# A change to a kernel

A Trainium2 kernel in Tile. Each change is traced through the code before it is run; then its result is given, and at the end why.

## The inputs

From the reference program:

~~~python
D_MODEL = 1024
BATCH = 1
SEQ = 512
DEPTH = 2
N_MIXERS = 3
N_SSD_LAYERS = (DEPTH + 2) // N_MIXERS
N_S5_LAYERS = (DEPTH + 1) // N_MIXERS
N_DSA_LAYERS = DEPTH // N_MIXERS
NORM_EPS = 1e-6
FFN_DIM = 2816
SSD_INNER = 2 * D_MODEL
SSD_HEAD_DIM = 64
SSD_HEADS = SSD_INNER // SSD_HEAD_DIM
SSD_GROUPS = 8
SSD_HEADS_PER_GROUP = SSD_HEADS // SSD_GROUPS
SSD_STATE = 128
SSD_CONV = 4
SSD_CONV_DIM = SSD_INNER + 2 * SSD_GROUPS * SSD_STATE
SSD_PROJ = SSD_INNER + SSD_CONV_DIM + SSD_HEADS
SCAN_CHUNK_MAX = 256
S5_GROUP_WIDTH = 16
S5_GROUPS = D_MODEL // S5_GROUP_WIDTH
S5_STATE = 64
ATTN_HEADS = 16
ATTN_HEAD_DIM = D_MODEL // ATTN_HEADS
IDX_HEADS = 8
IDX_DIM = 64
TOPK_MAX = 256
QUERY_BLOCK = 128
ROPE_THETA = 10000.0
DSA_Q = ATTN_HEADS * ATTN_HEAD_DIM
DSA_PROJ = DSA_SPLITS[-1] + IDX_HEADS
kernel_name = "hybrid_ssd_s5_dsa_macaron"
~~~

The reference program's inputs, by name, type and shape:

~~~text
x: float32 [1, 512, 1024]
ffn1_norm: float32 [2, 1024]
ffn1_w_in: float32 [2, 1024, 5632]
ffn1_w_out: float32 [2, 2816, 1024]
mix_norm: float32 [2, 1024]
ffn2_norm: float32 [2, 1024]
ffn2_w_in: float32 [2, 1024, 5632]
ffn2_w_out: float32 [2, 2816, 1024]
ssd_in_proj: float32 [1, 1024, 6176]
ssd_conv_w: float32 [1, 4, 4096]
ssd_conv_b: float32 [1, 4096]
ssd_dt_bias: float32 [1, 32]
ssd_a_log: float32 [1, 32]
ssd_d: float32 [1, 32]
ssd_gate_norm: float32 [1, 2048]
ssd_out_proj: float32 [1, 2048, 1024]
s5_b_re: float32 [1, 64, 64, 16]
s5_b_im: float32 [1, 64, 64, 16]
s5_c_re: float32 [1, 64, 16, 64]
s5_c_im: float32 [1, 64, 16, 64]
s5_lam_re: float32 [1, 64, 64]
s5_lam_im: float32 [1, 64, 64]
s5_log_step: float32 [1, 64]
s5_d: float32 [1, 1024]
s5_glu_w: float32 [1, 1024, 2048]
s5_glu_b: float32 [1, 2048]
dsa_in_proj: float32 [0, 1024, 1736]
dsa_out_proj: float32 [0, 1024, 1024]
final_norm: float32 [1024]
~~~

## The kernel

This version passes the check below. Parts that the changes do not touch are left out, as marked.

~~~python
import math
from contextlib import ExitStack
import concourse.bass as bass
import concourse.tile as tile
from concourse import mybir
from concourse.masks import make_identity
from concourse._compat import with_exitstack
F32 = mybir.dt.float32
F32R = mybir.dt.float32r
I32 = mybir.dt.int32
AF = mybir.ActivationFunctionType
OP = mybir.AluOpType
AX = mybir.AxisListType
T = 512
D = 1024
KD = 8
FF = 2816
FT = 22
# ... lines 19 to 22 left out
MAN = {mybir.EngineType.PE}
STAGES = ["f1_0", "ssd", "f2_0", "f1_1", "s5", "f2_1"]
@with_exitstack
def trunk_kernel(ctx, tc, x, ffn1_norm, ffn1_w_in, ffn1_w_out, mix_norm, ffn2_norm, ffn2_w_in, ffn2_w_out,
# ... lines 27 to 30 left out
    V, S, G, PE = nc.vector, nc.scalar, nc.gpsimd, nc.tensor
    const = ctx.enter_context(tc.tile_pool(name="const", bufs=1))
    wpool = ctx.enter_context(tc.tile_pool(name="wpool", bufs=3))
    hpool = ctx.enter_context(tc.tile_pool(name="hpool", bufs=8))
    work = ctx.enter_context(tc.tile_pool(name="work", bufs=2))
    psum = ctx.enter_context(tc.tile_pool(name="psum", bufs=4, space=bass.MemoryType.PSUM))
    dram = ctx.enter_context(tc.tile_pool(name="dram", bufs=1, space=bass.MemoryType.DRAM))
    def mm_ps():
        return psum.tile([128, 512], F32, tag="mm", name="mm", bufs=4)
    def aux_ps():
        return psum.tile([128, 512], F32, tag="aux", name="aux", bufs=4)
    def paced(dst, src):
        tc.keep_in_program_order(nc.sync.dma_start(dst, src))
    def rows_ap(src, r0, n, w=128):
        return bass.AP(tensor=src.tensor, offset=src.offset + r0 * w, ap=[[w, n], [1, w]])
# ... lines 46 to 56 left out
    xT = [const.tile([128, T], F32, name=f"xT{d}") for d in range(KD)]
    pre_es, xin_es = ExitStack(), ExitStack()
    pre = pre_es.enter_context(tc.tile_pool(name="pre0", bufs=2))
    xin = xin_es.enter_context(tc.tile_pool(name="xin", bufs=1))
    xt4 = xin.tile([128, 4, D], F32, name="xt4")
    def x_in(j, eng):
        js = slice(j * 256, j * 256 + 256)
        tc.keep_in_program_order(eng.dma_start(xt4[:, :, js], x[0].rearrange("(t p) d -> p t d", p=128)[:, :, js]))
    vrow = [xin.tile([n, 128], F32, name=f"vrow{i}") for i, n in enumerate((104, 128, 18, 16))]
    cols = [const.tile([128, v.shape[0]], F32, name=f"cols{i}") for i, v in enumerate(vrow)]
    C = {"f1": (3, 0), "cw": (1, 0), "sd": (2, 0), "dtb": (2, 16), "al": (2, 17)}
    def cols_of(i):
        n = vrow[i].shape[0]
        p = aux_ps()
        PE.transpose(p[:, :n], vrow[i], ident[0:n, 0:n])
# ... lines 72 to 76 left out
    for nm, src, n in (("mix", mix_norm, 16), ("f2", ffn2_norm, 16), ("fin", final_norm, 8),
                       ("gn", ssd_gate_norm, 16), ("cb", ssd_conv_b, 32), ("gb", s5_glu_b, 16)):
        G.dma_start(vrow[0][r:r + n], rows_ap(src, 0, n))
        C[nm] = (0, r)
        r += n
    G.dma_start(vrow[1], rows_ap(ssd_conv_w, 0, 128))
    sdr = xin.tile([16, 2], F32, name="sdr")
    G.dma_start(sdr, rows_ap(ssd_d, 0, 16, 2))
    for i, src in enumerate((ssd_dt_bias, ssd_a_log)):
        G.dma_start(vrow[2][16 + i:17 + i].rearrange("a (q h) -> a q h", q=4),
                    bass.AP(tensor=src.tensor, offset=src.offset, ap=[[32, 1], [0, 4], [1, 32]]))
# ... lines 88 to 91 left out
    def col(nm, j=0, n=1):
        i, r0 = C[nm]
        return cols[i][:, r0 + j:r0 + j + n]
    def both(*fs):
        return lambda: [f() for f in fs]
    def newton_rsqrt(ps4, n, scale):
        v = work.tile([128, 16], F32, name="nw_v")[:, :n]
        hv = work.tile([128, 16], F32, name="nw_h")[:, :n]
        y = work.tile([128, 16], F32, name="nw_y")[:, :n]
        a = work.tile([128, 16], F32, name="nw_a")[:, :n]
        V.tensor_scalar(v, ps4, scale, EPS, op0=OP.mult, op1=OP.add)
        V.tensor_scalar(hv, v, -0.5, None, op0=OP.mult)
        V.tensor_scalar(a.bitcast(I32), v.bitcast(I32), 1, None, op0=OP.logical_shift_right)
        V.tensor_scalar(y.bitcast(I32), a.bitcast(I32), -1, 0x5f3759df, op0=OP.mult, op1=OP.add)
        for _ in range(3):
# ... lines 107 to 110 left out
    def compact_sum(accs, p=None, first=True, last=True):
        p = p or aux_ps()
        for i, acc in enumerate(accs):
            for c in range(4):
                for q in range(4):
                    PE.matmul(p[q * 32:(q + 1) * 32, c:c + 1], acc[:, c * 128 + q * 32:c * 128 + q * 32 + 32],
                              ones[:, 0:1], start=first and i == 0 and c == 0, stop=last and i == len(accs) - 1,
                              skip_group_check=True)
        return p
    def bcast_rows(y4):
        p = aux_ps()
        for c in range(4):
            PE.transpose(p[:, c * 128:(c + 1) * 128], y4[:, c:c + 1].to_broadcast([128, 128]), ident)
        return p
    class Prep:
        def __init__(self, kind, gain, sink=None):
            self.kind, self.gain, self.sink = kind, gain, sink
            self.H, self.L = [None] * KD, [None] * KD
            self.acc = None
            self.later = []
        def square(self, d):
            sq = work.tile([128, T], F32, name="sq")
            S.activation(sq, xT[d], AF.Square)
            if d == 0:
                self.acc = work.tile([128, T], F32, name="acc", bufs=1)
                V.tensor_copy(self.acc, sq)
            elif d < KD - 1:
                V.tensor_tensor(self.acc, self.acc, sq, op=OP.add)
            else:
                self.sq = sq
        def take(self, d):
            g = col(self.gain[0], self.gain[1] + d)
            if self.kind == "hilo":
                h = hpool.tile([128, T], F32R, name="hH")
                S.activation(h, xT[d], AF.Copy, scale=g)
                lo = hpool.tile([128, T], F32R, name="hL")
                V.scalar_tensor_tensor(lo, xT[d], g, h.bitcast(F32), op0=OP.mult, op1=OP.subtract)
                self.H[d], self.L[d] = h, lo
                self.square(d)
            else:
                self.square(d)
                self.later.append(self.sink(d, g))
        def sums(self):
            self.ps = compact_sum([self.acc, self.sq])
        def flush(self):
            while self.later:
                self.later.pop(0)()
# ... lines 158 to 164 stand in the diff
        i = (eng or nc.sync).dma_start(st, src.rearrange("(k p) c -> p k c", p=128))
        return st, i
    def load_w(src, kt, eng=None):
        return split_w(fetch_w(src, kt, eng)[0], kt)
    def split_w(st, kt):
        hi = wpool.tile([128, KD, 128], F32R, name="whi", bufs=3)[:, :kt]
        S.copy(hi, st)
        lo = wpool.tile([128, KD, 128], F32R, name="wlo", bufs=3)[:, :kt]
        V.tensor_tensor(lo, st, hi.bitcast(F32), op=OP.subtract)
        return hi, lo
    def proj(ps, w, H, L, first=True, last=True):
        hi, lo = w
        n = len(H)
        for k in range(n):
            PE.matmul(ps, hi[:, k], H[k], start=first and k == 0, stop=False)
            PE.matmul(ps, hi[:, k], L[k], start=False, stop=False)
            PE.matmul(ps, lo[:, k], H[k], start=False, stop=last and k == n - 1)
    def ffn(pr, w_in, w_out, nxt, fill=(), ready=(), done=(), pad=0):
        fill, ready, done = list(fill), list(ready), list(done)
        def pop():
            if fill:
                fill.pop(0)()
        with tc.tile_pool(name="ffn", bufs=2) as fp:
            if pad:
                fp.tile([128, pad // 4], F32, name="pad", bufs=1)
            for a, b in PARTS:
                AH, AL = [], []
                for f in range(a, b):
                    if done:
                        pg, pu = done.pop(0)
                    else:
                        pg, pu = mm_ps(), mm_ps()
                        wg = ready.pop(0) if ready else load_w(w_in[:, f * 128:(f + 1) * 128], KD)
                        proj(pg, wg, pr.H, pr.L)
                        if f == 0:
                            pr.sums()
                        wu = ready.pop(0) if ready else load_w(w_in[:, FF + f * 128:FF + (f + 1) * 128], KD)
                        proj(pu, wu, pr.H, pr.L)
                        if f == 0:
                            pr.finish()
                    gt = fp.tile([128, T], F32, name="gt")
                    V.tensor_tensor(gt, pg, pr.rbc, op=OP.mult)
                    S.activation(gt, gt, AF.Silu)
                    up = fp.tile([128, T], F32, name="up")
                    V.tensor_tensor(up, pu, pr.rbc, op=OP.mult)
                    V.tensor_tensor(up, up, gt, op=OP.mult)
                    ah = fp.tile([128, T], F32R, name="ah", bufs=8)
                    S.copy(ah, up)
                    al = fp.tile([128, T], F32R, name="al", bufs=8)
                    V.tensor_tensor(al, up, ah.bitcast(F32), op=OP.subtract)
                    AH.append(ah)
                    AL.append(al)
                    pop()
                for d in range(KD):
                    po = mm_ps()
                    proj(po, load_w(w_out[a * 128:b * 128, d * 128:(d + 1) * 128], b - a), AH, AL)
                    V.scalar_tensor_tensor(xT[d], po, 0.5, xT[d], op0=OP.mult, op1=OP.add)
                    if b == FT:
                        nxt.flush()
                        nxt.take(d)
                    pop()
            while fill:
                fill.pop(0)()
        nxt.flush()
# ... lines 229 to 234 stand in the diff
            sc = es.enter_context(tc.tile_pool(name="ssdc", bufs=1))
            sp = es.enter_context(tc.tile_pool(name="ssd", bufs=2))
            sp.tile([128, 24], F32, name="pad", bufs=1)
            def dec2():
                m = sp.tile([128, 2, T], F32, name="dec")
                return m[:, 0], m[:, 1]
            wd = wpool.tile([128, KD, 128], F32, name="wst", bufs=4)
            nc.sync.dma_start(wd[:, :, 0:32], w_in[:, 6144:6176].rearrange("(k p) c -> p k c", p=128))
            for q in range(1, 4):
                G.tensor_copy(wd[:, :, q * 32:(q + 1) * 32], wd[:, :, 0:32])
            pd = mm_ps()
            proj(pd, split_w(wd, KD), pr.H, pr.L)
            pr.sums()
            pf = mm_ps()
            proj(pf, load_w(w_in[:, 4096:4224], KD), pr.H, pr.L)
            pr.finish()
            v = sp.tile([128, T], F32, name="y")
            V.tensor_tensor(v, pd, pr.rbc, op=OP.mult)
            V.tensor_scalar(v, v, col("dtb"), None, op0=OP.add)
            ax, ex = dec2()
            V.scalar_tensor_tensor(ax, v, -1.0, v, op0=OP.mult, op1=OP.max)
            S.activation(ex, ax, AF.Exp, scale=-1.0)
            w1 = sp.tile([128, T], F32, name="cv")
            V.tensor_scalar(w1, ex, 1.0, None, op0=OP.add)
            ln = sp.tile([128, T], F32, name="y")
            S.activation(ln, w1, AF.Ln)
            rw, dt = dec2()
            S.activation(rw, ln, AF.Exp, scale=-1.0)
            V.scalar_tensor_tensor(w1, w1, -1.0, ex, op0=OP.add, op1=OP.subtract)
            V.tensor_tensor(w1, w1, rw, op=OP.mult)
            V.scalar_tensor_tensor(dt, v, 0.0, ln, op0=OP.max, op1=OP.add)
            V.tensor_tensor(dt, dt, w1, op=OP.subtract)
            acol = sc.tile([128, 1], F32, name="acol")
            S.activation(acol, col("al"), AF.Exp)
            V.tensor_scalar(acol, acol, -1.0, None, op0=OP.mult)
# ... lines 270 to 291 left out
            def cs_rows(dst, h, parts):
                n = dst.shape[-1]
                G.dma_start(dst, bass.AP(tensor=d_cs.tensor, offset=d_cs.offset + h * T + T - n,
                                         ap=[[0, parts]] + [[T, k] for k in dst.shape[1:-1]] + [[1, n]]))
# ... lines 296 to 299 left out
            def dt_tok():
                ptk = aux_ps()
                for c in range(4):
                    PE.transpose(ptk[:, c * 128:(c + 1) * 128], pack[:, c * 128:(c + 1) * 128], ident)
                V.tensor_copy(tok.rearrange("p a b -> p (a b)"), ptk)
                pds = aux_ps()
                PE.matmul(pds[:, :128], ones[0:32], dd.rearrange("p a b -> p (a b)"), start=True, stop=True)
                V.tensor_copy(decS.rearrange("p a b -> p (a b)"), pds[:, :128])
            def conv(ct):
                c0 = 2048 + ct * 128
                p = pf
                if ct != 16:
                    p = mm_ps()
                    proj(p, load_w(w_in[:, c0:c0 + 128], KD), pr.H, pr.L)
                raws.append(raws.pop(0))
                raw = raws[0]
                V.tensor_tensor(raw[:, 4:], p, pr.rbc, op=OP.mult)
                cv = sp.tile([128, T], F32, name="cv")
                S.activation(cv, raw[:, 1:T + 1], AF.Copy, scale=col("cw", ct))
                for j in range(1, 4):
                    V.scalar_tensor_tensor(cv, raw[:, 1 + j:T + 1 + j], col("cw", j * 32 + ct), cv, op0=OP.mult,
                                           op1=OP.add)
                return cv
            def silu(cv, ct, nm):
                o = sp.tile([128, T], F32, name=nm)
                S.activation(o, cv, AF.Silu, bias=col("cb", ct))
                return o
            raws = [sc.tile([128, T + 4], F32, name=f"raw{i}") for i in range(2)]
            for raw in raws:
# ... lines 329 to 331 left out
            def pop():
                if pend:
                    pend.pop(0)()
            def out_rows(a, b, last=False):
                for d in range(KD):
                    po = mm_ps()
                    proj(po, load_w(w_out[a * 128:b * 128, d * 128:(d + 1) * 128], b - a), YH[a:b], YL[a:b])
                    V.tensor_tensor(xT[d], po, xT[d], op=OP.add)
                    if last:
                        nxt.take(d)
                    pop()
            def gate(ct, nm):
                p = mm_ps()
                proj(p, load_w(w_in[:, ct * 128:(ct + 1) * 128], KD), pr.H, pr.L)
                z = sp.tile([128, T], F32, name="cv")
                V.tensor_tensor(z, p, pr.rbc, op=OP.mult)
                sz = sp.tile([128, T], F32, name=nm)
                S.activation(sz, z, AF.Silu)
                return sz
            def scan(g, BT, CT, XS, SZ):
                st = {}
                def head():
                    pcb = aux_ps()
                    for c in range(4):
                        s = slice(c * 128, (c + 1) * 128)
                        PE.matmul(pcb[:, s], BT[:, s], CT[:, s], start=True, stop=True)
                    st["cb"] = sp.tile([128, T], F32, name="cb", bufs=1)
                    S.copy(st["cb"], pcb)
                    dtx = sp.tile([128, 4, 256], F32, name="dtx", bufs=1)
                    wx = sp.tile([128, 3, 256], F32, name="wx", bufs=1)
                    for c2 in range(2):
                        px = aux_ps()
                        for c in range(2):
                            for e in range(2):
                                PE.transpose(px[:, c * 256 + e * 128:c * 256 + e * 128 + 128],
                                             XS[e][:, (2 * c2 + c) * 128:(2 * c2 + c + 1) * 128], ident)
                        pv = px.rearrange("p (c h k) -> p c h k", c=2, h=4)
                        for dst, o in ((wx, 64), (dtx, 0)):
                            n = min(2, dst.shape[1] - 2 * c2)
                            V.tensor_tensor(dst[:, 2 * c2:2 * c2 + n].rearrange("p c (h k) -> p c h k", h=4), pv[:, :n],
                                            tok[:, 2 * c2:2 * c2 + n, o + 4 * g:o + 4 * g + 4][:, :, :, None]
                                            .to_broadcast([128, n, 4, 64]), op=OP.mult)
                    pbt = aux_ps()
                    for c in range(3):
                        s = slice(c * 128, (c + 1) * 128)
                        PE.transpose(pbt[:, s], BT[:, s], ident)
                    btok = sp.tile([128, 384], F32, name="btok", bufs=1)
                    S.copy(btok, pbt[:, :384])
                    st["dtx"], st["wx"], st["bt"] = dtx, wx, btok
                def states():
                    SS = [None] * 4
                    pst = [aux_ps() for _ in range(2)]
# ... lines 384 to 422 left out
                def outp(e):
# ... lines 424 to 431 left out
                    for c in range(4):
                        for hh in range(2):
                            s = slice(c * 128, (c + 1) * 128)
                            k0 = (2 * e + hh) * 64
# ... lines 436 to 457 left out
                def sums():
                    with tc.high_priority(4000):
                        norm()
# ... lines 461 to 464 left out
            fin = []
            for g in range(NG):
                BT = silu(conv(16 + g), 16 + g, "BT")
                pop()
                CT = silu(conv(24 + g), 24 + g, "CT")
                pop()
                XS, SZ = [], []
# ... lines 472 to 480 left out
                head, pend, last = scan(g, BT, CT, XS, SZ)
# ... lines 482 to 485 left out
                fin = [last]
# ... lines 487 to 493 left out
    s5 = {}
    def s5_setup(pp, part):
        if part == 0:
            s5["H"] = dram.tile([128, 64, 128], F32, name="d_H")
            s5["P"] = dram.tile([128, 64, 256], F32, name="d_P")
            s5["t"] = [dram.tile([128, 2, 8, 64], F32, name=f"d_t{i}") for i in range(8)]
            s5["dT"] = const.tile([16, 64], F32, name="p_dT")
        d_H, d_P, d_t = s5["H"], s5["P"], s5["t"]
        st = {}
        def sm(nm, n=64):
# ... lines 504 to 525 left out
            G.dma_start(st["step"], bass.AP(tensor=s5_log_step.tensor, offset=s5_log_step.offset,
                                               ap=[[0, 128], [1, 64]]))
# ... lines 528 to 579 left out
        def lam():
            lr, li, step = st["lr"], st["li"], st["step"]
            expf(step, step)
            yield
            a, th, n, s, sh, c = sm("a"), sm("th"), sm("n"), sm("s"), sm("sh"), sm("c")
# ... lines 585 to 650 left out
            for nm, e in (("ER", ER), ("EI", EI)):
                st[nm] = pp.tile([128, 64, 8], F32, name="p_r" + nm, bufs=1)
# ... lines 653 to 657 left out
            s5["rho"] = const.tile([128, 64], F32, name="rho")
# ... lines 659 to 753 left out
        def save(names):
            for nm in names:
                s5[nm] = dram.tile(list(st[nm].shape), F32, name="d_" + nm)
# ... lines 757 to 780 left out
    def s5_sink(d, g):
        hp = s5["up"].tile([128, 8, 64], F32, name="s5u")
        S.activation(hp.rearrange("p q k -> p k q"), xT[d].rearrange("p (k q) -> p k q", q=8), AF.Copy, scale=g)
        if "u" not in s5:
            s5["u"] = [dram.tile([128, 8, 64], F32, name=f"d_u{i}") for i in range(KD)]
# ... lines 786 to 790 left out
    def in_ops(i):
        if i not in s5_in:
            sp = s5["op"]
            U = sp.tile([128, 8, 64], F32, name="U", bufs=4)
            H = sp.tile([128, 8, 128], F32, name="opH", bufs=2)
            nc.sync.dma_start(H, s5["H"][:, gs8(i)])
            nc.sync.dma_start(U, s5["u"][i].rearrange("(g c) q k -> (c q) g k", c=16))
            tb = sp.tile([128, 2, 8, 64], F32, name="tb", bufs=3)
            nc.sync.dma_start(tb, s5["t"][i])
            s5_in[i] = U, H, tb
        return s5_in[i]
    def out_ops(i, h):
        if (i, h) not in s5_out:
            P_ = s5["op"].tile([128, 4, 256], F32, name="opP", bufs=5)
            nc.sync.dma_start(P_, s5["P"][:, i * 8 + h * 4:i * 8 + h * 4 + 4])
# ... lines 806 to 809 left out
    def glu_cols(j):
        c0 = (j % 2) * D + (j // 2) * 128
        return s5_glu_w[0, :, c0:c0 + 128]
    def res_w(j):
        st = wpool.tile([128, KD, 128], F32, name="wst", bufs=4)
        nc.sync.dma_start(st, glu_cols(j).rearrange("(k p) c -> p k c", p=128))
        hi = [hpool.tile([128, 4, 128], F32R, tag="hH", name="hH") for _ in range(2)]
        lo = [hpool.tile([128, 4, 128], F32R, tag="hL", name="hL") for _ in range(2)]
        for i in range(2):
            S.copy(hi[i], st[:, 4 * i:4 * i + 4])
            V.tensor_tensor(lo[i], st[:, 4 * i:4 * i + 4], hi[i].bitcast(F32), op=OP.subtract)
        res[j] = (hi, lo)
    def s5_stage(pr, nxt):
        with ExitStack() as es:
            sp = es.enter_context(tc.tile_pool(name="s5", bufs=2))
            rm = s5["op"].tile([128, 4, 16], F32, name="rm", bufs=1)
            V.tensor_tensor(rm, kmask[:, None, :].to_broadcast([128, 4, 16]),
                            pr.y4[:, :, None].to_broadcast([128, 4, 16]), op=OP.mult)
            p = aux_ps()
            PE.matmul(p[:, 0:64], qsel, rm.rearrange("p a b -> p (a b)"), start=True, stop=True)
            rL = s5["op"].tile([128, 64], F32, name="rL", bufs=1)
            V.tensor_copy(rL, p[:, 0:64])
            GH, GL = [None] * KD, [None] * KD
            def scan(i):
                U, W, tb = in_ops(i)
                V.tensor_tensor(U, U, rL[:, None, :].to_broadcast([128, 8, 64]), op=OP.mult)
                rh = sp.tile([128, 8, 64], F32, name="rh", bufs=1)
                G.memset(rh[:, :, 0:1], 0.0)
                G.tensor_copy(rh[:, :, 1:], s5["rho"][:, gs8(i)][:, :, None].to_broadcast([128, 8, 63]))
                pb = aux_ps()
                for g in range(8):
                    s = slice(g * 64, g * 64 + 64)
                    for hf in range(2):
                        m = slice(hf * 64, hf * 64 + 64)
                        PE.matmul(pb[m, s], W[:, g, m], U[:, g], start=True, stop=True)
                z1 = sp.tile([128, T], F32, name="z1", bufs=1)
                z2 = sp.tile([128, 8, 64], F32, name="z2")
                S.copy(fl(z2)[0:64], pb[64:128])
                S.copy(fl(z2)[64:128], pb[0:64])
# ... lines 849 to 855 left out
                G.memset(v1[:, :, 0:1], 0.0)
                S.copy(v2[0:64, :, 1:64], z[64:128, :, 0:63])
                S.copy(v2[64:128, :, 1:64], z[0:64, :, 0:63])
                V.tensor_tensor(v1[:, :, 1:64], z[:, :, 0:63], tb[:, 0, :, 0:63], op=OP.mult)
                V.tensor_tensor(v2[:, :, 1:64], v2[:, :, 1:64], tb[:, 1, :, 0:63], op=OP.mult)
                V.tensor_tensor(v1[:, :, 1:64], v1[:, :, 1:64], v2[:, :, 1:64], op=OP.subtract)
                return U, v1
            def mix(i, ins, gy):
                for h in range(2):
                    py = aux_ps()
                    for w, first in ((128, True), (0, False)):
                        for g in range(4):
                            for e in range(2):
                                PE.matmul(py[e * 64:e * 64 + 64, g * 128:g * 128 + 128], ins[e][0 if first else 1][:, h * 4 + g],
                                          out_ops(i + e, h)[:, g, w:w + 128], start=first and g == 0,
                                          stop=not first and g == 3, skip_group_check=True)
                    S.activation(gy[:, :, h * 4:h * 4 + 4].rearrange("p q g c -> p g q c"),
                                 py.rearrange("p (g q c) -> p g q c", g=4, q=8), AF.Gelu_apprx_tanh)
            def channels(i, gy):
# ... lines 875 to 877 left out
                for h in range(2):
                    pt = aux_ps()
                    for q in range(4):
                        PE.transpose(pt[:, q * 128:q * 128 + 128], gy[:, h * 4 + q].rearrange("p g c -> p (g c)"), ident)
                    pv = pt.rearrange("p (q e k) -> p q e k", q=4, e=2)
                    for e in range(2):
                        gh, gl = [t_[i + e][:, h * 256:h * 256 + 256].rearrange("p (q k) -> p q k", q=4) for t_ in (GH, GL)]
                        S.copy(gh, pv[:, :, e])
                        V.tensor_tensor(gl, pv[:, :, e], gh.bitcast(F32), op=OP.subtract)
            rps = [mm_ps() for _ in range(2 * NR)]
            def glu_k(i):
                for j in range(2 * NR):
                    hi, lo = res[j]
                    proj(rps[j], (hi[i // 4][:, i % 4:i % 4 + 1], lo[i // 4][:, i % 4:i % 4 + 1]), GH[i:i + 1],
                         GL[i:i + 1], first=i == 0, last=i == KD - 1)
            def glu_out(d, pv, pg):
                sg = sp.tile([128, T], F32, tag="z2", name="sg")
                S.activation(sg, pg, AF.Sigmoid, bias=col("gb", 8 + d))
                V.scalar_tensor_tensor(sg, pv, col("gb", d), sg, op0=OP.add, op1=OP.mult)
                xv = xT[d].rearrange("p (k q) -> p q k", q=8)
                V.tensor_tensor(xv, xv, sg.rearrange("p (q k) -> p q k", q=8), op=OP.add)
                nxt.take(d)
            ins = {}
            for i in range(0, KD + 2, 2):
                if i < KD:
# ... lines 903 to 905 left out
                    mix(i - 2, ins[i - 2], gy)
                if i >= 4:
                    glu_k(i - 4)
                    glu_k(i - 3)
                if i:
                    channels(i - 2, gy)
            p0, w0 = aux_ps(), load_w(glu_cols(2 * NR), KD, eng=G)
            n0 = KD - 2
            proj(p0, [w_[:, :n0] for w_ in w0], GH[:n0], GL[:n0], last=False)
            for i in (KD - 2, KD - 1):
                glu_k(i)
            proj(p0, [w_[:, n0:] for w_ in w0], GH[n0:], GL[n0:], first=False)
            for d in range(NR):
                glu_out(d, rps[2 * d], rps[2 * d + 1])
            for d in range(NR, KD):
                pp = []
                for j in (2 * d, 2 * d + 1):
                    if j == 2 * NR:
                        pp.append(p0)
                        continue
                    pp.append(aux_ps() if d in (2, 3) else mm_ps())
                    proj(pp[-1], load_w(glu_cols(j), KD, eng=G), GH, GL)
                glu_out(d, *pp)
    fin = {}
    def fin_sink(d, g):
        if "o" not in fin:
            fin["o"] = fin["p"].tile([128, 4, D], F32, name="fo", bufs=1)
        xg = fin["p"].tile([128, T], F32, name="xg")
        S.activation(xg, xT[d], AF.Copy, scale=g)
        def rows():
            p = aux_ps()
            for t in range(4):
                PE.transpose(p[:, t * 128:(t + 1) * 128], xg[:, t * 128:(t + 1) * 128], ident)
            V.tensor_copy(fin["o"][:, :, d * 128:(d + 1) * 128], p.rearrange("p (t c) -> p t c", t=4))
        return rows
# ... lines 941 to 947 stand in the diff
        if st == "s5":
            s5["op"] = op_es.enter_context(tc.tile_pool(name="s5op", bufs=2))
            s5["up"] = up_es.enter_context(tc.tile_pool(name="s5u", bufs=2))
            return Prep("s5", ("mix", 8), s5_sink)
        L = int(st[-1])
        return Prep("hilo", (st[:2], 8 * L))
    stages = list(STAGES)
    stages.append(None)
    prep = prep_for(stages[0])
    pre0 = s5_setup(pre, 0)
    wq = []
    def first_w(j, eng):
        c0 = (j % 2) * FF + (j // 2) * 128
        st_, ins = fetch_w(ffn1_w_in[0][:, c0:c0 + 128], KD, eng)
        tc.keep_in_program_order(ins)
        wq.append(st_)
    first_w(0, nc.sync)
    x_in(1, nc.sync)
    first_w(1, nc.sync)
    x_in(2, nc.sync)
    x_in(3, nc.sync)
    first_w(2, nc.sync)
    first_w(3, nc.sync)
    done = [(mm_ps(), mm_ps()) for _ in range(2)]
    with tc.manual_schedule(engines={mybir.EngineType.Activation, mybir.EngineType.DVE, mybir.EngineType.PE}):
        xps, w = {}, {}
        def turn(d):
            xps[d] = aux_ps()
            for t in range(4):
                PE.transpose(xps[d][:, t * 128:(t + 1) * 128], xt4[:, t, d * 128:(d + 1) * 128], ident)
        def split_x(d):
            p, g = xps[d], col(prep.gain[0], prep.gain[1] + d)
            prep.H[d] = hpool.tile([128, T], F32R, name="hH")
            S.activation(prep.H[d], p, AF.Copy, scale=g)
            prep.L[d] = hpool.tile([128, T], F32R, name="hL")
            V.scalar_tensor_tensor(prep.L[d], p, g, prep.H[d].bitcast(F32), op0=OP.mult, op1=OP.subtract)
        def part(i, j, k, n=1):
            proj(done[i][j], [w_[:, k:k + n] for w_ in w[2 * i + j]], prep.H[k:k + n], prep.L[k:k + n], first=k == 0,
                 last=k + n == KD)
        S.activation(warm, ones[:, 0:1], AF.Copy, scale=ones[:, 0:1])
        cols_of(3)
        def keep_x(d):
            if d % 2:
                S.copy(xT[d], xps[d])
            else:
                V.tensor_copy(xT[d], xps[d])
# ... lines 994 to 999 left out
        w[0] = split_w(wq[0], KD)
# ... lines 1001 to 1005 left out
        part(0, 0, 0, 2)
        w[1] = split_w(wq[1], KD)
        part(0, 0, 2, 2)
# ... lines 1009 to 1011 left out
        part(0, 1, 0, 4)
# ... lines 1013 to 1015 left out
        w[2] = split_w(wq[2], KD)
        part(0, 0, 4, 2)
        part(0, 1, 4, 2)
        part(0, 0, 6, 2)
        for d in range(KD - 1):
            prep.square(d)
        w[3] = split_w(wq[3], KD)
        part(0, 1, 6, 2)
        part(1, 0, 0, KD)
        prep.square(KD - 1)
        prep.sums()
        part(1, 1, 0, 4)
        prep.finish()
        part(1, 1, 4, 4)
        first_w(4, nc.sync)
        ready = [split_w(wq[4], KD)]
        late_cols()
    xin_es.close()
    ffns = [s for s in stages[:-1] if s[0] == "f"]
    s5_pre = []
    if "s5" in stages:
        before = [s for s in stages[:stages.index("s5")] if s[0] == "f"]
        s5_pre = before[-3:-1]
    for i, s in enumerate(stages[:-1]):
        pr, prep = prep, prep_for(stages[i + 1])
        nxt = prep
        if s == "ssd":
            with tc.manual_schedule(engines=MAN):
                ssd(pr, nxt)
        elif s == "s5":
            with tc.manual_schedule(engines=MAN):
                s5_stage(pr, nxt)
            op_es.close()
        else:
            L = int(s[-1])
            wi, wo = (ffn1_w_in, ffn1_w_out) if s[:2] == "f1" else (ffn2_w_in, ffn2_w_out)
            if s in s5_pre[:1]:
                ffn(pr, wi[L], wo[L], nxt, fill=pre0, ready=ready, done=done, pad=224)
                pre_es.close()
            elif s in s5_pre:
                with tc.tile_pool(name="pre1", bufs=2) as pp:
                    ffn(pr, wi[L], wo[L], nxt, fill=s5_setup(pp, 1))
            elif stages[i + 1] == "s5":
                fill = [lambda: None] * 46
                for j in range(2):
                    for h in range(2):
                        fill[24 + 4 * h + 2 * j] = lambda j=j, h=h: out_ops(j, h)
                for j in range(2):
                    fill[40 + 2 * j] = lambda j=j: in_ops(j)
                fill[44] = lambda: out_ops(2, 0)
                for j in range(2 * NR):
                    fill[39 + 2 * j] = lambda j=j: res_w(j)
# ... lines 1068 to 1074 stand in the diff
        else:
            S.activation(fin["o"][:, t], fin["o"][:, t], AF.Copy, scale=prep.y4[:, t:t + 1])
        (nc.sync, nc.scalar)[t % 2].dma_start(out[0, t * 128:(t + 1) * 128, :], fin["o"][:, t])
_INS = ["x", "ffn1_norm", "ffn1_w_in", "ffn1_w_out", "mix_norm", "ffn2_norm", "ffn2_w_in", "ffn2_w_out",
        "ssd_in_proj", "ssd_conv_w", "ssd_conv_b", "ssd_dt_bias", "ssd_a_log", "ssd_d", "ssd_gate_norm",
        "ssd_out_proj", "s5_b_re", "s5_b_im", "s5_c_re", "s5_c_im", "s5_lam_re", "s5_lam_im", "s5_log_step", "s5_d",
        "s5_glu_w", "s5_glu_b", "final_norm"]
_OUTS = [((1, 512, 1024), "float32")]
def kernel(**inputs):
    import numpy as _np
    import concourse.bacc as _bacc
    import concourse.tile as _tile
    from concourse import mybir as _mybir
    from concourse.bass_utils import run_bass_kernel_spmd as _run
    nc = _bacc.Bacc("TRN2", target_bir_lowering=False, num_devices=1)
    arrays, args = {}, []
    for name in _INS:
        a = _np.ascontiguousarray(inputs[name])
        arrays[f"in_{name}_dram"] = a
        args.append(nc.dram_tensor(f"in_{name}_dram", a.shape, _mybir.dt.from_np(a.dtype), kind="ExternalInput").ap())
    for i, (shape, dtype) in enumerate(_OUTS):
        dt = _mybir.dt.from_np(_np.dtype(dtype))
        args.append(nc.dram_tensor(f"out_{i}_dram", shape, dt, kind="ExternalOutput").ap())
    with _tile.TileContext(nc, schedule_with_timeline_sim=True) as tc:
        trunk_kernel(tc, *args)
    r = _run(nc, [arrays], core_ids=[0])
    return r.results[0]["out_0_dram"]
~~~

## The check

Each version is built for the chip and then run in the instruction-level simulator with its race detector on. The run must end, and the outputs must be finite and agree with the reference within bounds. A version can fail by a data race, a semaphore race, a deadlock, NaN or inf, wrong values, a read of memory that it has not written, or a refusal by the build. The simulator fills memory that was never written with NaN and refuses most reads of bytes that still belong to an earlier tile. Tile gives a tile its slot at its first write; tiles of one tag take their slots in the order in which the code first writes them, while other ready work may be reordered; a deadlock over slots is found when the kernel is built. The race detector takes semaphore waits and drains, with what follows from them, as order. Queue order serves between TensorE's matmuls and transposes, except in the row-tile case below; on another engine it does not order a compute instruction's write after an earlier compute instruction's read, whatever the distance. It also counts as data races, when nothing orders them, two engines on one PSUM bank and 32-partition quadrant, reads included; two matmuls from different row tiles of one tiling mode into one bank and quadrant; and two Pool instructions in which different Q7 cores both read or both write the same 16 partitions, the cores being counted from each operand's start partition. A wait on an engine's compute instruction covers its earlier compute instructions. Most reads of SBUF or PSUM bytes last written under another tensor's name are refused, padding included.

## Change 1, to the kernel above

~~~diff
--- before.py
+++ after.py
@@ -158,7 +158,7 @@
         def finish(self):
             self.y4 = newton_rsqrt(self.ps[:, 0:4], 4, 1.0 / D)
             if self.kind == "hilo":
-                self.rbc = work.tile([128, T], F32, name="rbc")
+                self.rbc = work.tile([128, T], F32, name="rbc", bufs=1)
                 S.copy(self.rbc, bcast_rows(self.y4))
     def fetch_w(src, kt, eng=None):
         st = wpool.tile([128, KD, 128], F32, name="wst", bufs=4)[:, :kt]
@@ -229,6 +229,289 @@
         if nxt.kind != "hilo":
             nxt.sums()
             nxt.finish()
+    def accumulate(dst, src):
+        G.dma_start(dst, src, accum_op=OP.add)
+    ALL = {mybir.EngineType.PE, mybir.EngineType.Activation, mybir.EngineType.DVE, mybir.EngineType.Pool,
+           mybir.EngineType.SP}
+    def ffn7(pr, w_in, w_out, nxt, parts, fill=(), late=None):
+        fill = list(fill)
+        c0, c1 = slice(0, 256), slice(256, 512)
+        items, at = [], {}
+        def add(key, src, kt):
+            at[key] = len(items)
+            items.append((src, kt))
+        for p, (a, b) in enumerate(parts):
+            for f in range(a, b):
+                add(("g", f), w_in[:, f * 128:(f + 1) * 128], KD)
+                if p == 0:
+                    add(("u", f), w_in[:, FF + f * 128:FF + (f + 1) * 128], KD)
+            for d in range(KD):
+                add((p, d), w_out[a * 128:b * 128, d * 128:(d + 1) * 128], b - a)
+        raws, whole = [], {}
+        def fetch_to(j):
+            while len(raws) < min(j + 1, len(items)):
+                raws.append(fetch_w(*items[len(raws)])[0])
+        def split(j):
+            if j < len(items) and j not in whole:
+                fetch_to(j)
+                whole[j] = split_w(raws[j], items[j][1])
+        sevens = list(range(parts[0][1], FT))
+        es = ExitStack()
+        fp = es.enter_context(tc.tile_pool(name="ffn7", bufs=max(b - a for a, b in parts)))
+        es7 = ExitStack()
+        sv = es7.enter_context(tc.tile_pool(name="seven", bufs=2, side="right"))
+        TH, TL = [None] * 4, [None] * 4
+        def pop():
+            if fill:
+                fill.pop(0)()
+        def build(k):
+            st = {}
+            g0, g1 = col(pr.gain[0], pr.gain[1] + k), col(pr.gain[0], pr.gain[1] + k + 4)
+            def parts_of_u():
+                n = st["n"] = sv.tile([128, 4, 256], F32, tag="ut", name="tn", bufs=3)
+                for i, c in ((1, c0), (0, c1)):
+                    V.scalar_tensor_tensor(n[:, i], xT[k][:, c], g0, pr.rbc[:, c], op0=OP.mult, op1=OP.mult)
+            def parts_of_v():
+                n = st["n"]
+                t = st["t"] = sv.tile([128, 4, 256], F32, tag="ut", name="tt", bufs=3)
+                V.scalar_tensor_tensor(n[:, 2:4].rearrange("p j c -> p (j c)"), xT[k + 4], g1, pr.rbc, op0=OP.mult,
+                                       op1=OP.mult)
+                V.tensor_tensor(t[:, 1], n[:, 1], n[:, 0], op=OP.subtract)
+            def sums():
+                n, t = st["n"], st["t"]
+                V.tensor_tensor(t[:, 3], n[:, 3], n[:, 0], op=OP.subtract)
+                V.scalar_tensor_tensor(t[:, 2], t[:, 1], -1.0, n[:, 3], op0=OP.mult, op1=OP.subtract)
+                V.scalar_tensor_tensor(t[:, 0], t[:, 2], -1.0, n[:, 2], op0=OP.mult, op1=OP.subtract)
+            def halves(j0, j1, src):
+                if TH[k] is None:
+                    TH[k] = sv.tile([128, 7, 256], F32R, name="th", bufs=4)
+                    TL[k] = sv.tile([128, 7, 256], F32R, name="tl", bufs=4)
+                S.copy(TH[k][:, j0:j1], src)
+                V.tensor_tensor(TL[k][:, j0:j1], src, TH[k][:, j0:j1].bitcast(F32), op=OP.subtract)
+            return [parts_of_u, parts_of_v, sums, lambda: halves(0, 4, st["t"]), lambda: halves(4, 7, st["n"][:, 1:4])]
+        def mul(ps, w, j, first=False):
+            hi, lo = w
+            for k in range(4):
+                mh, ml = TH[k][:, j], TL[k][:, j]
+                PE.matmul(ps[:, c0], hi[:, k], mh, start=first and k == 0, stop=False, skip_group_check=True)
+                PE.matmul(ps[:, c0], hi[:, k], ml, start=False, stop=False, skip_group_check=True)
+                PE.matmul(ps[:, c0], lo[:, k], mh, start=False, stop=k == 3, skip_group_check=True)
+        def gated(up, sign, gt, out):
+            AH, AL = out
+            V.scalar_tensor_tensor(up, up, sign, gt, op0=OP.mult, op1=OP.mult)
+            ah = fp.tile([128, T], F32R, name="ah")
+            S.copy(ah, up)
+            al = fp.tile([128, T], F32R, name="al")
+            V.tensor_tensor(al, up, ah.bitcast(F32), op=OP.subtract)
+            AH.append(ah)
+            AL.append(al)
+        pairs = {}
+        class Pair:
+            def __init__(self, f):
+                self.f, self.W = f, {}
+                j = FF + f * 128
+                self.u = sv.tile([128, KD, 128], F32, tag="ut", name="wu", bufs=3)
+                nc.sync.dma_start(self.u, w_in[:, j:j + 128].rearrange("(k p) c -> p k c", p=128))
+            def four(self, j, src, pool=None):
+                hi = hpool.tile([128, 4, 128], F32R, tag="hH", name="hH") if pool is None else \
+                    pool.tile([128, 4, 128], F32R, name="mh")
+                S.copy(hi, src)
+                lo = hpool.tile([128, 4, 128], F32R, tag="hL", name="hL") if pool is None else \
+                    pool.tile([128, 4, 128], F32R, name="ml")
+                V.tensor_tensor(lo, src, hi.bitcast(F32), op=OP.subtract)
+                self.W[j] = hi, lo
+            def five(self):
+                self.x5 = aux_ps().rearrange("p (k c) -> p k c", k=4)
+                V.tensor_tensor(self.x5, self.u[:, 0:4], self.u[:, 4:8], op=OP.add)
+            def add7(self):
+                fetch_to(at["g", self.f])
+                self.g = raws[at["g", self.f]]
+                accumulate(self.u[:, 0:4], self.g[:, 0:4])
+            def six(self):
+                V.tensor_tensor(self.u[:, 4:8], self.x5, self.g[:, 0:4], op=OP.add)
+            def add3(self):
+                accumulate(self.u[:, 4:8], self.g[:, 4:8])
+            def s5(self):
+                self.four(5, self.x5)
+            def s4(self):
+                self.four(4, self.u[:, 4:8], sv)
+            def s6(self):
+                self.four(6, self.u[:, 4:8])
+            def s7(self):
+                self.four(7, self.u[:, 0:4])
+            def s3(self):
+                self.four(3, self.u[:, 4:8])
+            def s12(self):
+                j = at["g", self.f]
+                split(j)
+                h, lo = whole[j]
+                self.W[1], self.W[2] = (h[:, 0:4], lo[:, 0:4]), (h[:, 4:8], lo[:, 4:8])
+            def acc_u4(self):
+                S.copy(self.up[:, c1], self.A[:, c0])
+            def c22(self):
+                V.tensor_tensor(self.up[:, c1], self.up[:, c1], self.E[:, c0], op=OP.add)
+            def silu0(self):
+                S.activation(self.gt[:, c0], self.gt[:, c0], AF.Silu)
+            def silu1(self):
+                S.activation(self.gt[:, c1], self.A[:, c0], AF.Silu)
+            def c21(self):
+                V.tensor_tensor(self.up[:, c0], self.up[:, c0], self.E[:, c0], op=OP.add)
+        def new_pair():
+            if len(pairs) < len(sevens):
+                f = sevens[len(pairs)]
+                pairs[f] = Pair(f)
+        def iteration(i, prev, more, out):
+            P = pairs[i]
+            N = pairs.get(i + 1) if more else None
+            P.gt, P.up = sv.tile([128, T], F32, name="gt"), sv.tile([128, T], F32, name="up")
+            j = at["g", i]
+            new_pair()
+            fetch_to(j + 3)
+            P.A, P.B = mm_ps(), mm_ps()
+            mul(P.A, P.W[1], 4, first=True)
+            if prev:
+                prev.acc_u4()
+            if N:
+                N.five()
+                N.add7()
+            if prev:
+                prev.c22()
+            split(j + 1)
+            if N:
+                N.s12()
+                N.s5()
+            S.copy(P.gt[:, c0], P.A[:, c0])
+            if prev:
+                mul(prev.A, prev.W[3], 6)
+            if N:
+                N.s4()
+                N.six()
+            if prev:
+                prev.silu0()
+                prev.silu1()
+            P.s3()
+            mul(P.B, P.W[2], 5, first=True)
+            V.tensor_tensor(P.gt[:, c0], P.gt[:, c0], P.B[:, c0], op=OP.add)
+            if prev:
+                mul(prev.E, prev.W[4], 0)
+                prev.c21()
+            mul(P.A, P.W[6], 2)
+            if N:
+                N.s6()
+                N.add3()
+            S.copy(P.up[:, c0], P.A[:, c0])
+            if prev:
+                gated(prev.up, -1.0, prev.gt, out)
+            P.E = aux_ps()
+            mul(P.E, P.W[7], 3, first=True)
+            if N:
+                N.s7()
+            else:
+                split(j + 2)
+            mul(P.A, P.W[5], 1)
+            pop()
+        fetch_to(2)
+        split(0)
+        split(1)
+        with tc.manual_schedule(engines=ALL):
+            todo = []
+            for p, (a, b) in enumerate(parts):
+                out = AH, AL = [], []
+                prev = None
+                for f in range(a, b):
+                    if p:
+                        iteration(f, prev, f + 1 < b, out)
+                        prev = pairs[f]
+                        continue
+                    pg, pu = mm_ps(), mm_ps()
+                    proj(pg, whole[2 * f], pr.H, pr.L)
+                    split(2 * f + 2)
+                    fetch_to(2 * f + 5)
+                    gt, up = sv.tile([128, T], F32, name="gt"), sv.tile([128, T], F32, name="up")
+                    if f == 0:
+                        pr.sums()
+                    else:
+                        for _ in range(2):
+                            todo and todo.pop(0)()
+                        V.tensor_tensor(gt, pg, pr.rbc, op=OP.mult)
+                        S.activation(gt, gt, AF.Silu)
+                    proj(pu, whole[2 * f + 1], pr.H, pr.L)
+                    split(2 * f + 3)
+                    fetch_to(2 * f + 6)
+                    if f == 0:
+                        pr.finish()
+                        V.tensor_tensor(gt, pg, pr.rbc, op=OP.mult)
+                        S.activation(gt, gt, AF.Silu)
+                        for k in range(4):
+                            todo += build(k)
+                    else:
+                        for _ in range(2):
+                            todo and todo.pop(0)()
+                    V.tensor_tensor(up, pu, pr.rbc, op=OP.mult)
+                    gated(up, 1.0, gt, out)
+                    pop()
+                n = b - a
+                last = b == FT
+                pos = []
+                steps = {}
+                if not last:
+                    def step(name):
+                        return lambda: getattr(pairs[b], name)()
+                    new_pair()
+                    if p == 0:
+                        new_pair()
+                    steps = {0: ["five"], 1: ["s5"], 2: ["s4"], 3: ["add7", "six"], 4: ["s6", "add3"], 6: ["s7"],
+                             7: ["s12"]}
+                def part(d, k0, k1):
+                    h, lo = whole[at[p, d]]
+                    proj(pos[d], (h[:, k0:k1], lo[:, k0:k1]), AH[k0:k1], AL[k0:k1], first=k0 == 0, last=k1 == n)
+                for d in range(KD):
+                    j = at[p, d]
+                    pos.append(mm_ps())
+                    outs = [d]
+                    if prev and d == 0:
+                        part(0, 0, n - 1)
+                        prev.acc_u4()
+                        prev.c22()
+                        mul(prev.A, prev.W[3], 6)
+                        prev.silu0()
+                        prev.silu1()
+                        mul(prev.E, prev.W[4], 0)
+                        prev.c21()
+                        gated(prev.up, -1.0, prev.gt, out)
+                        if last:
+                            es7.close()
+                            if late:
+                                late()
+                        outs = []
+                    elif prev and d == 1:
+                        part(1, 0, n - 1)
+                        part(0, n - 1, n)
+                        part(1, n - 1, n)
+                        outs = [0, 1]
+                    else:
+                        part(d, 0, n)
+                    if d < KD - 1 or last:
+                        split(j + 2)
+                    fetch_to(j + 5)
+                    for nm in steps.get(d, ()):
+                        getattr(pairs[b], nm)()
+                    todo and todo.pop(0)()
+                    for e in outs:
+                        V.scalar_tensor_tensor(xT[e], pos[e], 0.5, xT[e], op0=OP.mult, op1=OP.add)
+                        if last:
+                            nxt.flush()
+                            nxt.take(e)
+                        pop()
+                while not last and todo:
+                    todo.pop(0)()
+            while fill:
+                fill.pop(0)()
+            nxt.flush()
+            if nxt.kind != "hilo":
+                nxt.sums()
+                nxt.finish()
+        es.close()
     def ssd(pr, nxt):
         w_in, w_out = ssd_in_proj[0], ssd_out_proj[0]
         with ExitStack() as es:
@@ -941,7 +1224,6 @@
     op_es, up_es = ExitStack(), ExitStack()
     def prep_for(st):
         if st is None:
-            fin["p"] = ctx.enter_context(tc.tile_pool(name="fin", bufs=2))
             return Prep("final", ("fin", 0), fin_sink)
         if st == "ssd":
             return Prep("hilo", ("mix", 0))
@@ -1068,7 +1350,10 @@
                 ffn(pr, wi[L], wo[L], nxt, fill=fill)
                 up_es.close()
             else:
-                ffn(pr, wi[L], wo[L], nxt)
+                def late():
+                    fin["p"] = ctx.enter_context(tc.tile_pool(name="fin", bufs=2, side="right"))
+                with tc.manual_schedule(engines=MAN):
+                    ffn7(pr, wi[L], wo[L], nxt, ((0, 5), (5, 11), (11, 17), (17, 22)), late=late)
     for t in range(4):
         if t % 2:
             V.tensor_scalar(fin["o"][:, t], fin["o"][:, t], prep.y4[:, t:t + 1], None, op0=OP.mult)
~~~

### Trace

1. Hunks in order.
 - `rbc` goes from 2 work buffers to 1, saving 2 KiB per partition.
 - `accumulate` and `ffn7` are new. They add pool `ffn7` (tags ah and al, 6 bufs each) and right-side pool `seven` (tag "ut" bufs=3, th and tl bufs=4, gt, up, mh and ml bufs=2). They take PSUM from tags mm and aux, split weights through wst/whi/wlo, put Pair weights in hpool's hH and hL, and run five engines in manual order.
 - The pool behind `fin["p"]` moves from `prep_for(None)` into `late()`.
 - The last FFN stage calls `ffn7` with parts (0,5), (5,11), (11,17), (17,22).

2. `rbc`, bufs=1. Is the old tile still read when `finish` writes the next one? `pr.finish()` of a stage comes after the previous stage's last use of its own `rbc`. In `ffn7` the reads are the f=0..4 multiplies and `build`, all of one tile. Tile orders the slot reuse.

3. Algebra. Do seven products give gate and up? n1=X00, n0=X01, n2=X10, n3=X11; t1=X00-X01, t3=X11-X01, t2=X01-X00-X11, t0=X00-X01+X11-X10.
 - W1=g0, W2=g1, W4=u1, W5=u0+u1, W6=u0+u1+g0, W7=u0+g0, W3=u0+u1+g0+g1.
 - With the up rows negated this is Winograd's form. A collects P1, P6, P5, P3 in turn: after P1 it is copied to gt c0, after P6 to up c0, after P5 to up c1, and after P3 it is the gate c1.
 - E holds P7, then P7 plus u1·t0. The final sign is `gated(prev.up, -1.0, ...)`, which undoes the negation. The values are consistent.

4. Pair contents. `s4` copies u[4:8] before `six` overwrites it; `s6` precedes `add3`; `s7` follows `add7`; `s3` follows `add3`. `five` writes PSUM in fp32, and `six` takes one PSUM and one SBUF operand, within the one-PSUM-input limit for VectorE.

5. Accumulating DMA. It is issued from `G`, the engine that the Trainium skill's DMA page requires for accumulate. That page also warns that another access of the same bytes may land between its read and its write. The accesses around it are u[0:4] by `five` before and `s7` after, both through tracked tiles, so Tile waits on completion.

6. Space, bytes per partition.
 - seven: ut 12288, th 28672, tl 28672, gt 4096, up 4096, mh 4096, ml 4096 = 86016.
 - ffn7: 24576. wpool: 16384+12288+12288 = 40960. hpool: 32768. work, from visible tags: sq 4096, acc 2048, rbc 2048, four small tiles 512 = 8704. xT: 16384.
 - Sum 209408 against about 212992, leaving 3584. Visible constants cols (1064), rho (256) and dT (256) leave about 2008. The definitions of ident, ones, qsel and the rest are left out, so this total cannot be finished; it is tight but not shown to overflow.

7. Tag "ut", three slots, shared by `tn`, `tt` and `wu`. How many are live at once? Run `todo` by hand.
 - At f=0 the four `build(k)` calls append 5 items each: 20 items, numbered 0 to 19. No todo pop happens at f=0.
 - f=1 pops 2+2: items 0–3. f=2: 4–7. f=3: 8–11. f=4: 12–15.
 - Build 3 is items 15–19. Item 15, its `parts_of_u`, is therefore the last one popped before the output phase; it writes tn3. Items 16–19 remain: `parts_of_v`, `sums` and the two `halves`.

8. First writes of "ut" in code order: tn0, tt0, tn1, tt1, tn2, tt2, tn3. The last reads of tt2 and tn2 are items 13 and 14, so after item 15 only tn3 holds a slot and two are free.
 - Next comes `if not last: ... new_pair()` and `if p == 0: new_pair()`. Each constructor runs `self.u = sv.tile(..., tag="ut", ..., bufs=3)` and at once `nc.sync.dma_start(self.u, ...)`. u of pair 5 and u of pair 6 take the two free slots.
 - Only then does d=0 reach `todo and todo.pop(0)()`, item 16: `t = st["t"] = sv.tile(..., tag="ut", name="tt", bufs=3)`. Its first write is `V.tensor_tensor(t[:, 1], n[:, 1], n[:, 0], ...)`. This fourth live tile finds three slots taken.

9. Can any of the three be released first?
 - tn3: its last read is item 19, `halves(4, 7, st["n"][:, 1:4])`, with ScalarE and VectorE reads. Item 17, `sums`, needs tt3 on VectorE before it, and under `manual_schedule(engines=ALL)` VectorE keeps code order, so item 19's subtract stands behind the blocked write.
 - u5: still wanted by `s4`, `six`, `s7` in the steps, and `s3` in iteration 5, all with VectorE work after item 16.
 - u6: its first reads are `N.five()` in iteration 5, later again.
 - Every release thus requires a VectorE instruction queued after the write that waits for a slot.

10. Could the slot order save it, with tt3 written before u6? Tiles of one tag get their first write in code order, and both `new_pair` calls precede item 16. The SP loads of u5 and u6 need only preceding fetches: raw 14 reuses raw 10's wst slot, freed by `split(10)`, called earlier in f=4. So the loads are able to go first. Could a larger slot count apply? All three names pass bufs=3. The cycle closes on this tag.

11. Remaining places. In steady state u(i+3) may be requested before `P.s3()` of pair i, but only SP waits there: pair i's `s3` needs no later load, and `fetch_to(j+3)` of the previous iteration already covered raw j+2. `late()` opens after `es7.close()` and before the first final `take`, so `fin["p"]` exists when `fin_sink` reads it.

12. Weighing. The algebra and the accumulate ordering hold; the space total is tight with constants unseen. The slot cycle in the output phase of part 0 does not depend on timing: tn3, u5 and u6 fill "ut", and tt3 waits behind its own users. The forecast is a deadlock, most likely reported while the kernel is built.

Verdict before the run: it deadlocks (chance of passing: 6 in 100).

### Result

The version deadlocked.

~~~text
DeadlockException: Deadlock detected!
Tile wst_14560 (needed by I-14561, InstDMACopy from kernel.py::165) is waiting for a slot of tag 'wst' (without tag= or offset=, a tile's tag is its name) of pool 'wpool' (bufs=4); all of that tag's slots are held by wst_14424, wst_14465, wst_14502, wst_14530.
Tile tt_14506 (needed by I-14508, InstTensorTensor from kernel.py::279) is waiting for a slot of tag 'ut' of pool 'seven' (bufs=3); all of that tag's slots are held by tn_14469, wu_14478, wu_14480.
If the tiles on a line above must be live at the same time, raise bufs= for their tag or give some of them another tag.
  line 1383, in kernel: with _tile.TileContext(nc, schedule_with_timeline_sim=True) as tc:
~~~

## Trying a fix

Steps 7 to 10: `tt_14506` waits behind `tn_14469`, `wu_14478` and `wu_14480`; `wst_14560` waits as a consequence. The second load must follow `todo`; three bufs stay. Step 11 missed the same slip: later output phases request pairs 13 and 20, the latter blocking SP's `w_out` fetches.

~~~diff
--- before.py
+++ after.py
@@ -458,5 +458,4 @@
                     def step(name):
                         return lambda: getattr(pairs[b], name)()
-                    new_pair()
                     if p == 0:
                         new_pair()
@@ -506,4 +505,6 @@
                 while not last and todo:
                     todo.pop(0)()
+                if p == 0:
+                    new_pair()
             while fill:
                 fill.pop(0)()
~~~

Part 0's output phase now holds `tn`, pair 5's load and `tt`; pair 6 is loaded once `todo` is empty. Iteration i then requests pair i+2, so exactly three loads are live and the last pair, 21, is requested in iteration 19. No bytes are added. Recounts of wst, whi, mm, aux, hH, mh and ah show no cycle. Hidden space limits and races in the accumulating loads remain the risk. Chance of passing: 82 in 100.

The patched version passed the check.

The run confirms that both edits together pass the check; neither was run alone, and the patched version was not run on a chip. The patch cures the fault, giving up pair 6's load under part 0's output phase and the later extra prefetch. "The second load must follow `todo`" is too strong: item 18, popped at d=2, already frees `tt`. "exactly three loads are live" should read at most three.

## Why change 1 failed

The rule that decides the case is Tile's, settled from the tools' source: tiles of one tag are first written in code order, and each tile's first write waits for a free slot. `manual_schedule(engines=ALL)` adds that a release standing later in VectorE's order cannot come before the waiting write. Before the change the last stage called `ffn`, which has no tag 'ut', no deferred `todo` and no kept order over five engines.

On a chip. The build stops while the instructions are being ordered, so no program exists and nothing reaches a chip.

The trace in hindsight. Steps 7 to 10 decided it and hold, down to the holders.

Step 11 closes too early with "only SP waits there". Pairs 5 and 6, twelve iterations and the `new_pair()` that ends part (5, 11) reach 19, so the `new_pair()` that ends part (11, 17) asks for pair 20 while 17, 18 and 19 hold three slots. SP then stands before the remaining output-weight fetches, and pair 17's `s3` comes only after that output phase: a likely second cycle, which no run showed. The patched version drops that call.

Step 6 rested on left-out constants, and its sums recount correctly. The build stopped on slots; the patched version changes no tile's size or count, and it fits.

To carry over. When several tile names share one tag and deferred work is popped from a list, count the tiles live at each pop, prefetches included. In an order-kept region, when all slots of the tag are held, check that at least one holder's release neither stands behind the write that waits for the slot nor depends on it.
